# A change to a kernel

A Trainium2 kernel in Tile for eight cores. Each change is traced through the code before it is run; then its result is given, and at the end why.

## The inputs

From the reference program:

~~~python
D_MODEL = 1024
BATCH = 1
SEQ = 1024
DEPTH = 2
GRID_W = 64
CTX_LEN = 256
N_MIXERS = 2
D_INNER = D_MODEL
HEAD_DIM = 64
N_HEADS = D_INNER // HEAD_DIM
N_FGROUPS = 8
FGROUP_DIM = D_INNER // N_FGROUPS
LORA_DECAY = 64
LORA_ICLR = 64
LORA_VRES = 32
N_DIR = 2
N_TSHIFT = 6
N_FOURIER = (DEPTH + 1) // 2
N_RWKV = DEPTH // 2
RMS_EPS = 1e-6
GN_EPS = 64e-5
kernel_name = "fnet_rwkv7_sandwich_adaln_prefix_trunk"
_drawn_inputs = setup_float32
def setup_float32(seed: int = 0) -> dict:
    key = jax.random.key(0)
    ks = iter(jax.random.split(key, 40))
    nrm = lambda shape, s: jax.random.normal(next(ks), shape, jnp.float32) * s
    nv = max(N_RWKV - 1, 0)
    return {
        "x": nrm((BATCH, SEQ, D_MODEL), 1.0),
        "c": nrm((BATCH, D_MODEL), 1.0),
        "ctx": nrm((BATCH, CTX_LEN, D_MODEL), 1.0),
        "c_ctx": nrm((D_MODEL,), 1.0),
        "mod_w": nrm((DEPTH, D_MODEL, 3 * D_MODEL), D_MODEL ** -0.5),
        "mod_b": nrm((DEPTH, 3 * D_MODEL), 0.02),
        "norm_pre": 1.0 + nrm((DEPTH, D_MODEL), 0.05),
        "norm_post": 1.0 + nrm((DEPTH, D_MODEL), 0.05),
        "f_w_in": nrm((N_FOURIER, D_MODEL, 2 * D_INNER), D_MODEL ** -0.5),
        "f_w_mix": nrm((N_FOURIER, N_FGROUPS, FGROUP_DIM, FGROUP_DIM), FGROUP_DIM ** -0.5),
        "f_b_mix": nrm((N_FOURIER, D_INNER), 0.02),
        "f_w_out": nrm((N_FOURIER, D_INNER, D_MODEL), D_INNER ** -0.5),
        "r_mu": jax.random.uniform(next(ks), (N_RWKV, N_TSHIFT, D_MODEL), jnp.float32),
        "r_w_in": nrm((N_RWKV, 4, D_MODEL, D_INNER), D_MODEL ** -0.5),
        "r_w0": jax.random.uniform(next(ks), (N_RWKV, N_DIR, D_INNER), jnp.float32, minval=-3.0, maxval=0.5),
        "r_w1": nrm((N_RWKV, N_DIR, D_MODEL, LORA_DECAY), D_MODEL ** -0.5),
        "r_w2": nrm((N_RWKV, N_DIR, LORA_DECAY, D_INNER), 0.5 * LORA_DECAY ** -0.5),
        "r_a0": nrm((N_RWKV, N_DIR, D_INNER), 0.5),
        "r_a1": nrm((N_RWKV, N_DIR, D_MODEL, LORA_ICLR), D_MODEL ** -0.5),
        "r_a2": nrm((N_RWKV, N_DIR, LORA_ICLR, D_INNER), LORA_ICLR ** -0.5),
        "r_v0": nrm((nv, D_INNER), 0.5),
        "r_v1": nrm((nv, D_MODEL, LORA_VRES), D_MODEL ** -0.5),
        "r_v2": nrm((nv, LORA_VRES, D_INNER), LORA_VRES ** -0.5),
        "r_k_k": 1.0 + nrm((N_RWKV, D_INNER), 0.1),
        "r_k_a": 1.0 + nrm((N_RWKV, D_INNER), 0.1),
        "r_r_k": nrm((N_RWKV, N_HEADS, HEAD_DIM), 0.1),
        "r_ln_w": 1.0 + nrm((N_RWKV, D_INNER), 0.05),
        "r_ln_b": nrm((N_RWKV, D_INNER), 0.01),
        "r_w_out": nrm((N_RWKV, D_INNER, D_MODEL), D_INNER ** -0.5),
    }
def setup_float32(seed=0):
    import zlib
    import numpy as np
    out = dict(_drawn_inputs(seed))
    spreads = {}
    factors = {'f_b_mix': 3.676, 'r_ln_w': 2.852, 'r_ln_b': 40.768}
    for name, (base, spread) in spreads.items():
        noise = np.random.default_rng([zlib.crc32(name.encode()), seed]).standard_normal(out[name].shape)
        drawn = base * np.exp(spread * noise) if base else spread * noise
        out[name] = __import__('jax').numpy.asarray(drawn.astype(out[name].dtype))
    for name, factor in factors.items():
        out[name] = (out[name] * factor).astype(out[name].dtype)
    return out
def setup_inputs():
    return {k: jnp.asarray(v).astype(jnp.bfloat16) for k, v in setup_float32(0).items()}
~~~

## The kernel

This version passes the check below. Parts that the changes do not touch are left out, as marked.

~~~python
import numpy as np
import ml_dtypes
from concourse import bass, mybir
BF = mybir.dt.bfloat16
F32 = mybir.dt.float32
AF = mybir.ActivationFunctionType
ALU = mybir.AluOpType
AX = mybir.AxisListType
NPBF = ml_dtypes.bfloat16
G8 = [list(range(8))]
ALLAX = ("core_a", "core_b", "hbm")
D = 1024
# ... lines 13 to 18 left out
CDEC = float(np.exp(-0.5))
# ... lines 20 to 34 left out
def _consts():
    t = np.arange(1024)
    ang = 2 * np.pi * ((t[:, None] * t[None, :]) % 1024) / 1024
    cosL = np.cos(ang) / 32.0
    sinL = np.sin(ang) / 32.0
    half = np.stack([cosL[:, :512], sinL[:, :512]], axis=1)
    half = half.reshape(8, 128, 2, 512).transpose(1, 0, 2, 3)
    c512 = cosL[:, 512].reshape(8, 128).T
    tc_ = np.arange(256)
    angc = 2 * np.pi * ((tc_[:, None] * tc_[None, :]) % 256) / 256
    dc = np.stack([np.cos(angc) / 16.0, np.sin(angc) / 16.0], axis=1)
    dc = dc.reshape(8, 32, 2, 256).transpose(1, 0, 2, 3)
    cc = np.arange(128)
    a128 = 2 * np.pi * ((cc[:, None] * cc[None, :]) % 128) / 128
    chn = np.stack([np.cos(a128), -np.sin(a128)], axis=1) / np.sqrt(128.0)
    ident = np.eye(128)
    p = np.arange(128)
    same = (p[:, None] // 64) == (p[None, :] // 64)
    tri = np.zeros((128, 4, 128))
    tri[:, 0] = same & (p[:, None] <= p[None, :])
    tri[:, 1] = same & (p[:, None] < p[None, :])
    tri[:, 2] = same & (p[:, None] >= p[None, :])
# ... lines 57 to 82 stand in the diff
    nc = tc.nc
    out = outs[0]
    V, S, P, PE = nc.vector, nc.scalar, nc.gpsimd, nc.tensor
    def dump(name, ap):
        if DBG is None:
            return
        d = nc.dram_tensor("dbg_" + name, list(ap.shape), ap.dtype)
        DBG.append("dbg_" + name)
        nc.sync.dma_start(out=d[:], in_=ap)
    def tt(out, in0, in1, op, eng=None):
        return (eng or V).tensor_tensor(out=out, in0=in0, in1=in1, op=op)
    def stt(out, in0, scalar, in1, op0, op1):
        return V.scalar_tensor_tensor(out=out, in0=in0, scalar=scalar, in1=in1, op0=op0, op1=op1)
    def act(out, in_, func, **kw):
        return S.activation(out=out, in_=in_, func=func, **kw)
    def mm(out, lhsT, rhs, start=True, stop=True):
        return PE.matmul(out, lhsT, rhs, start=start, stop=stop)
# ... lines 100 to 106 left out
    with es:
        cst = es.enter_context(tc.sbuf_pool(name="cst", bufs=1))
        glob = es.enter_context(tc.sbuf_pool(name="glob", bufs=1))
        small = cst.tile([128, small_np.shape[1]], BF, name="small")
        cc2 = cst.tile([128, 2, 8], BF, name="cc2")
        nc.scalar.dma_start(out=cc2[:, 0, :], in_=ins["c"][0].rearrange("(p k) -> p k", k=8))
        nc.scalar.dma_start(out=cc2[:, 1, :], in_=ins["c_ctx"][:].rearrange("(p k) -> p k", k=8))
        o = 0
        def take(n):
            nonlocal o
            r = small[:, o:o + n]
            o += n
            return r
        idt = cst.tile([128, 128], BF, name="idt")
# ... lines 121 to 132 stand in the diff
        nc.scalar.dma_start(out=modb[:], in_=ins["mod_b"][:, :].partition_broadcast(2))
        cols = cst.tile([128, 128], F32, name="cols")
        modc = [cst.tile([128, 24, 2], F32, name=f"modc{l}") for l in range(2)]
        Aco = [cst.tile([128, 8, 2], F32, name=f"Aco{l}") for l in range(2)]
        GP = [cst.tile([128, 8, 2], F32, name=f"GP{l}") for l in range(2)]
        ov = es.enter_context(tc.sbuf_pool(name="ov", bufs=1, side="right"))
        wfu = ov.tile([128, 8, D], BF, name="wfu", offset=0)
        wfz = ov.tile([128, 8, D], BF, name="wfz", offset=16384)
        half = ov.tile([128, 8, 2, 512], BF, name="half", offset=34816)
        wfo = ov.tile([128, 8, D], BF, name="wfo", offset=34816 + 16384)
        x1 = glob.tile([128, 8, TT], F32, name="x1")
        xT = glob.tile([128, 8, TT], BF, name="xT")
        wp = tc.sbuf_pool(name="wp", bufs=1)
        wpp = wp.__enter__()
        with tc.sbuf_pool(name="l0", bufs=1) as l0:
# ... lines 148 to 155 left out
            def load(dst, src, k0, k1):
                for k in range(k0, k1):
                    nc.sync.dma_start(out=dst[:, 2 * k:2 * k + 2, :], in_=src[k * 256:(k + 1) * 256, :].rearrange("(a p) n -> p a n", p=128))
            def gate(src, *aps):
                for ap in aps:
                    sv = src
                    while len(sv.shape) < len(ap.shape):
                        sv = sv.unsqueeze(1)
                    V.tensor_copy(out=ap, in_=sv.broadcast_to(list(ap.shape)))
# ... lines 165 to 201 left out
            def fm_hat(pool, src, rs):
                xh = pool.tile([128, 8, TT], BF, name="xh")
                for g in range(2):
                    k4 = slice(4 * g, 4 * g + 4)
                    tt(xh[:, k4, 0:TL], src[:, k4, 0:TL], rs[:, 0:TL].unsqueeze(1).broadcast_to([128, 4, TL]), ALU.mult)
                tt(xh[:, :, TL:TT], src[:, :, TL:TT], rs[:, TL:TT].unsqueeze(1).broadcast_to([128, 8, TCX]), ALU.mult, eng=P)
                return xh
            def fm_mod(xh, l, dst):
                bl = lambda ap, n: ap.broadcast_to([128, 8, n])
                for g in range(2):
                    for kb in range(4 * g, 4 * g + 4):
                        if kb % 4 < 2:
                            V.tensor_scalar(out=dst[:, kb, 0:TL], in0=xh[:, kb, 0:TL], scalar1=Aco[l][:, kb, 0:1],
                                            scalar2=modc[l][:, kb, 0:1], op0=ALU.mult, op1=ALU.add)
                        else:
                            act(dst[:, kb, 0:TL], xh[:, kb, 0:TL], AF.Identity, scale=Aco[l][:, kb, 0:1], bias=modc[l][:, kb, 0:1])
                xc = xh[:, :, TL:TT]
                tt(xc, xc, bl(Aco[l][:, :, 1:2], TCX), ALU.mult, eng=P)
                tt(dst[:, :, TL:TT], xc, bl(modc[l][:, 0:8, 1:2], TCX), ALU.add, eng=P)
            with tc.psum_pool(name="ps0", bufs=1) as ps:
                sc2 = l0.tile([128, 8, 2], BF, name="sc2")
                act(sc2[:].rearrange("p k m -> p m k"), cc2[:], AF.Silu)
                pcol = ps.tile([128, 128], BF, name="pcol")
                PE.transpose(pcol[:], rows[:], ident)
                V.tensor_copy(out=cols[:], in_=pcol[:])
                def mod_send(l, ps):
                    pm = ps.tile([2, 384], F32, name="pm")
                    for kb in range(8):
                        mm(pm[:], sc2[:, kb, :], mw[l][:, kb, :], start=(kb == 0), stop=(kb == 7))
                    mine = l0.tile([2, 384], BF, name=f"mine{l}")
                    tt(mine[:], pm[:], modb[:, l, :], ALU.add)
                    with tc.collective(replica_groups=G8, shared_outs=[modall[l][:]], sems=1) as cc:
                        (recv,) = cc.sems
                        inc = cc.remote_dma_broadcast_einops(modall[l][:], mine[:], remote_sem=recv, repeat="R p f -> S p R f")
                        cc.wait_inc(recv, inc, acquire=[modall[l][:]])
                def mod_cols(l, ps):
                    pmc = ps.tile([128, 24, 2], F32, name="pmc")
                    mflat = modall[l][:].rearrange("p r f -> p (r f)")
                    for oc in range(24):
                        mm(pmc[:, oc, :], mflat[:, oc * 128:(oc + 1) * 128], ident[0:2, 0:2])
                    V.tensor_copy(out=modc[l][:], in_=pmc[:])
                    stt(Aco[l][:], modc[l][:, 8:16, :], 1.0,
                        cols[:, 8 * l:8 * l + 8].unsqueeze(2).broadcast_to([128, 8, 2]), ALU.add, ALU.mult)
                    tt(GP[l][:], modc[l][:, 16:24, :],
                       cols[:, 16 + 8 * l:24 + 8 * l].unsqueeze(2).broadcast_to([128, 8, 2]), ALU.mult)
# ... lines 247 to 249 left out
                for kb in range(8):
                    PE.transpose(pxt[:, kb, :], xin[:, kb * 128:(kb + 1) * 128], ident)
                    PE.transpose(pct[:, kb, :], cin[:, kb * 128:(kb + 1) * 128], ident[0:32, 0:32])
# ... lines 253 to 267 left out
            with tc.psum_pool(name="ps1", bufs=1) as ps, tc.psum_pool(name="ps1b", bufs=4) as psb:
# ... lines 269 to 279 left out
                with tc.collective(replica_groups=G8, shared_outs=[Ur[:]], sems=1) as cc:
                    (recv,) = cc.sems
                    inc = cc.remote_dma_broadcast_einops(Ur[:], U[:], remote_sem=recv, rearrange="R (S i) b t -> S (R i) b t")
# ... lines 283 to 293 left out
            with tc.psum_pool(name="ps2", bufs=1) as ps:
                pcw = ps.tile([128, 2, 128], F32, name="pcw")
                for a in range(2):
                    mm(pcw[:, a, :], chn[:, a, :], wmix[:])
# ... lines 298 to 300 left out
                for b in range(8):
                    PE.transpose(put[:, b, :], Ur[:, b, 0:TL], ident)
                    PE.transpose(puc[:, b, :], Ur[:, b, TL:TT], ident)
# ... lines 304 to 313 left out
                for R in range(8):
                    mm(pP[:], ut[:, R, :], half[:, R, 0, :], start=(R == 0), stop=(R == 7))
                for R in range(8):
                    mm(pQ[:], ut[:, R, :], half[:, R, 1, :], start=(R == 0), stop=(R == 7))
                for R in range(8):
                    mm(p5[:], ut[:, R, :], c512[:, R:R + 1], start=(R == 0), stop=(R == 7))
                for a in range(2):
                    for R in range(8):
                        mm(pcx[:, a, :], uc[:, R, :], dc[:, R, a, :], start=(R == 0), stop=(R == 7))
# ... lines 323 to 325 left out
                act(QT[:, 0:512], pQ[:], AF.Copy)
                V.memset(QT[:, 512:513], 0.0)
                act(QT[:, 513:1024], QT[:, 511:0:-1], AF.Copy, scale=-1.0)
                act(PQc[:], pcx[:], AF.Copy)
            with tc.psum_pool(name="ps3", bufs=1) as ps:
# ... lines 331 to 340 left out
                for g in range(0, 10, 4):
                    e = min(g + 4, 10)
                    tt(F_[:, g:e, :], pf[:, g:e, :], bmix[:].unsqueeze(1).broadcast_to([128, e - g, 128]), ALU.add)
# ... lines 344 to 346 left out
                with tc.collective(replica_groups=G8, shared_outs=[Fr[:]], sems=1) as cc:
                    (recv,) = cc.sems
                    inc = cc.remote_dma_broadcast_einops(Fr[:], F_[:], remote_sem=recv, rearrange="R (S i) b c -> S (R i) b c")
                    cc.wait_inc(recv, inc, acquire=[Fr[:]])
                for g0, g1 in ((0, 3), (3, 6), (6, 8)):
                    pz = ps.tile([128, 3, TT], F32, name="pz", bufs=3)
# ... lines 353 to 357 left out
                for bb in range(10):
                    PE.transpose(pft[:, bb, :], Fr[:, bb, :], ident)
# ... lines 360 to 371 left out
            with tc.psum_pool(name="ps4", bufs=1) as ps:
# ... lines 373 to 383 left out
                for g, (g0, g1) in enumerate(((0, 3), (3, 6), (6, 8))):
# ... lines 385 to 392 left out
                for g, (g0, g1) in enumerate(((0, 3), (3, 6), (6, 8))):
                    tt(on[:, g0:g1], pos[g][:, 0:g1 - g0], rso[:].unsqueeze(1).broadcast_to([128, g1 - g0, TT]), ALU.mult)
                    for kb in range(g0, g1):
                        stt(x1[:, kb, 0:TL], on[:, kb, 0:TL], GP[0][:, kb, 0:1], xT[:, kb, 0:TL], ALU.mult, ALU.add)
                tt(on[:, :, TL:TT], on[:, :, TL:TT], GP[0][:, :, 1:2].broadcast_to([128, 8, TCX]), ALU.mult, eng=P)
                tt(x1[:, :, TL:TT], on[:, :, TL:TT], xT[:, :, TL:TT], ALU.add, eng=P)
                dump("x1", x1[:])
        recvs = ov.tile([128, 7, 8, TT], BF, name="recvs", offset=0)
        wro = ov.tile([128, 8, D], BF, name="wro", offset=17920)
        x1tok = glob.tile([128, D], F32, name="x1tok")
        sz2 = glob.tile([128, 8, TL], BF, name="sz2")
        ov2 = es.enter_context(tc.sbuf_pool(name="ov2", bufs=1, side="right"))
        tok = ov2.tile([128, 7, 10, 128], BF, name="tok")
        K_, V_, R_ = tok[:, 0], tok[:, 1], tok[:, 6, 2:10]
        def b10(ap, n=10):
            return ap.unsqueeze(1).broadcast_to([128, n, 128])
        with tc.sbuf_pool(name="l1", bufs=1) as l1:
            wr[3] = ov.tile([128, 8, D], BF, name="wr3", offset=34816)
            wr[0] = ov.tile([128, 8, D], BF, name="wr0", offset=34816 + 16384)
# ... lines 412 to 422 left out
            with tc.sbuf_pool(name="l1h", bufs=1) as lh, tc.psum_pool(name="ps5", bufs=1) as ps:
# ... lines 424 to 426 left out
                eds = ov.tile([128, 10, 520], BF, name="eds", offset=0)
                edr = ov.tile([128, 10, 520], BF, name="edr", offset=16384)
                P.memset(eds[:], 0.0)
                P.memset(edr[:, 0], 0.0)
                P.memset(edr[:, 9], 0.0)
# ... lines 432 to 434 left out
                for e, t0, tcx in ((toup, 0, TL), (todn, 64, TT - 1)):
                    V.tensor_copy(out=e[:, 0:512].rearrange("p (k t) -> p k t", k=8), in_=h1[:, :, t0:t0 + 64])
                    V.tensor_copy(out=e[:, 512:520].unsqueeze(2), in_=h1[:, :, tcx:tcx + 1])
                with tc.collective(replica_groups=G8, shared_outs=[edr[:, 1:9]], sems=1) as cc:
                    (recv,) = cc.sems
                    inc = cc.remote_dma_broadcast_einops(edr[:, 1:9], eds[:, 1:9], remote_sem=recv, rearrange="R P S F -> S P R F")
# ... lines 441 to 448 left out
                tt(pre[:, :, 1:64], pre[:, :, 1:64], hrf[:, :, 0:63], ALU.add)
                tt(pre[:, :, 0:63], pre[:, :, 0:63], hrf[:, :, 1:64], ALU.add)
                stt(pre[:], pre[:], 0.25, hrf, ALU.mult, ALU.subtract)
# ... lines 452 to 454 left out
                tt(prc[:, :, 1:31], hc[:, :, 0:30], hc[:, :, 2:32], ALU.add)
                V.tensor_copy(out=prc[:, :, 0:1], in_=hc[:, :, 1:2])
                V.tensor_copy(out=prc[:, :, 31:32], in_=hc[:, :, 30:31])
                stt(prc[:], prc[:], 0.5, hc[:], ALU.mult, ALU.subtract)
# ... lines 459 to 462 left out
                stt(dx[:, :, 0:64], lat_(up), 0.25, prk[:, :, 0, :], ALU.mult, ALU.add)
                stt(dx[:, :, 64:128], lat_(dn), 0.25, prk[:, :, 1, :], ALU.mult, ALU.add)
                stt(dx[:, :, TL:TL + 1], up[:, 512:520].unsqueeze(2), 0.5, prc[:, :, 0:1], ALU.mult, ALU.add)
                stt(dx[:, :, TT - 1:TT], dn[:, 512:520].unsqueeze(2), 0.5, prc[:, :, 31:32], ALU.mult, ALU.add)
# ... lines 467 to 472 left out
                P.tensor_copy(out=xhi[:], in_=x1[:, :, 0:TL])
                tt(xlo[:], x1[:, :, 0:TL], xhi[:], ALU.subtract, eng=P)
                pxk = ps.tile([128, 2, 512], F32, name="pxk")
                for kb in range(8):
                    dst = pxk[:, kb // 4, (kb % 4) * 128:(kb % 4 + 1) * 128]
                    mm(dst, xhi[:, kb, :], ident, start=True, stop=False)
                    mm(dst, xlo[:, kb, :], ident, start=False, stop=True)
                act(x1tok[:], pxk[:].rearrange("p a f -> p (a f)"), AF.Copy)
            l1b = tc.sbuf_pool(name="l1b", bufs=1)
            lb = l1b.__enter__()
            send = lb.tile([128, 7, 8, TT], BF, name="send")
            def mix(m, tag, n):
                t = lb.tile([128, 8, TT], BF, name="xs", bufs=3)
                for kb in range(8):
                    stt(t[:, kb, 0:n], dx[:, kb, 0:n], cols[:, 32 + 8 * m + kb:33 + 8 * m + kb], h1[:, kb, 0:n], ALU.mult, ALU.add)
                return t
            def a2a(q0, q1):
                with tc.collective(replica_groups=G8, shared_outs=[recvs[:, q0:q1]], sems=1) as cc:
                    (recv,) = cc.sems
                    inc = cc.remote_dma_broadcast_einops(
                        recvs[:, q0:q1].rearrange("p q b t -> p (q b t)"), send[:, q0:q1].rearrange("p q b t -> p (q b t)"),
                        remote_sem=recv, rearrange="R (S i) f -> S (R i) f")
# ... lines 495 to 503 left out
            with tc.psum_pool(name="ps6", bufs=8) as ps:
# ... lines 505 to 507 left out
                def proj(q, m, slot):
                    xs = mix(m, "p", TT)
                    wv = wr[q][:].rearrange("p k (q b) -> p k b q", b=8)
                    for g0, g1 in ((0, 3), (3, 6), (6, 8)):
# ... lines 512 to 515 left out
                        act(send[:, slot, g0:g1, :], pu[:, 0:g1 - g0, :], AF.Copy)
                def to_tok(q):
                    pt = ps.tile([128, 8, 128], BF, name="pj")
                    for b in range(8):
                        PE.transpose(pt[:, b, :], recvs[:, q, b, 0:TL], ident)
                    dst = tok[:, q, 2:10, :].rearrange("p r (i b) -> p b r i", b=8)
                    src = pt[:].rearrange("p b (r i) -> p b r i", r=8)
                    if q in (0, 3, 4, 6):
                        V.tensor_copy(out=dst, in_=src)
                    else:
                        act(dst, src, AF.Copy)
                    if q < 6:
                        tk = tokc[q // 2 if q < 2 else 1][:, :, q if q < 2 else q - 2, :]
                        pt2 = ps.tile([128, 8, 128], BF, name="pj")[0:32]
                        for b in range(8):
                            PE.transpose(pt2[:, b, :], recvs[:, q, b, TL:TT], ident)
                        dst = tk.rearrange("p r (i b) -> p b r i", b=8)
                        src = pt2.rearrange("p b (r i) -> p b r i", r=8)
                        if q in (1, 2, 5):
                            V.tensor_copy(out=dst, in_=src)
                        else:
                            act(dst, src, AF.Copy)
# ... lines 538 to 545 left out
                for m, w1x, w2x, slot, c0 in ((4, w1t, w2t, 2, 0), (5, a1t, a2t, 4, 2)):
# ... lines 547 to 553 left out
                    act(hz[0:64], ph[0:64, 0:2], AF.Tanh if m == 4 else AF.Copy)
# ... lines 555 to 568 left out
                tt(km, K_, b10(kab[:]), ALU.mult, eng=P)
                tt(kc[:], K_, km, ALU.subtract, eng=P)
                act(sqk[:], kk, AF.Square)
                V.reduce_sum(out=nrm[:], in_=sqk[:].rearrange("p t (h j) -> p (t h) j", h=2), axis=AX.X)
                V.tensor_scalar(out=nrm[:], in0=nrm[:], scalar1=1e-24, scalar2=None, op0=ALU.max)
                tt(nrm[:], nrm[:], mhalf[:], ALU.pow, eng=P)
# ... lines 575 to 578 left out
                tt(kkv, kkv, nrm[:].unsqueeze(2).broadcast_to([128, 20, 64]), ALU.mult)
                xs = mix(3, "g", TL)
                for g0, g1 in ((0, 4), (4, 8)):
                    pz = ps.tile([128, 4, TL], F32, name="pj")
                    for b in range(g0, g1):
                        for kb in range(8):
                            mm(pz[:, b - g0, :], wr[3][:, kb, b * 128:(b + 1) * 128], xs[:, kb, 0:TL], start=(kb == 0), stop=(kb == 7))
                    sgz2 = lb.tile([128, 4, TL], F32, name="sgz2")
                    act(sgz2[:], pz[:], AF.Sigmoid)
                    tt(sz2[:, g0:g1, :], sgz2[:], pz[:], ALU.mult)
                to_tok(6)
            l1b.__exit__(None, None, None)
# ... lines 591 to 601 stand in the diff
            kd = ov2.tile([128, 2, 8, 128], BF, name="tokc2")
            qry = ov2.tile([128, 4, 8, 128], BF, name="tokc4")
            Qall, rrk, yb = qry[:, 0:2], qry[:, 2], qry[:, 3]
            bon = ov2.tile([128, 10, 128], BF, name="sqk")
            Dk = sc2.tile([128, 2, 10, 2], F32, name="Dk")
            yT = sc2.tile([128, 8, 128], BF, name="yT")
# ... lines 608 to 615 stand in the diff
                T0, c0 = order[n][0]
                V.memset(Sall[:, n, T0, c0], 0.0)
            def hv(ap, w, m):
                return ap.rearrange("p (g w e) -> p g w e", w=2, e=m)[:, :, w, :]
            def hvb(ap, w, m):
                return ap.rearrange("p b (g w e) -> p b g w e", w=2, e=m)[:, :, :, w, :]
            with tc.psum_pool(name="psA", bufs=2) as pA, tc.psum_pool(name="psL", bufs=4) as pL:
                pC = pT = pL
                pG = pA
                pD = pC.tile([128, 2, 10, 2], F32, name="pl")
                for n in range(2):
                    for T in range(10):
                        mm(pD[:, n, T, :], tok[:, 2 + n, T, :], ind)
                act(Dk[:], pD[:], AF.Exp, scale=-CDEC)
# ... lines 630 to 643 stand in the diff
                    rf = st.tile([128, 2, 128], BF, name=f"rf{n}")
                    ep = st.tile([128, 3, 2, 128], BF, name="ep")
                    tm = st.tile([128, 2, 2, 128], BF, name="tm")
                    pc = pC.tile([128, 2, 2, 128], F32, name="pl")
                    for kind in range(2):
                        mm(pc[:, kind], tri[:, 2 * n + kind, :], tok[:, 2 + n, Ts, :])
                    act(ep[:, 0], pc[:, 0], AF.Exp, scale=CDEC)
                    if lat:
                        act(ep[:, 1:3], pc[:], AF.Exp, scale=-CDEC)
# ... lines 653 to 655 left out
                    kdt = kd[:, n, Ta - 2:Ta] if lat else tm[:, 1]
                    tt(tm[:, 0], km[:, Ts], av, ALU.mult)
                    tt(kdt, tm[:, 0], kc[:, Ts], ALU.add)
                    tt(kf[:], kdt, ep[:, 0], ALU.mult)
                    tt(AW[:, :, 0, :], kk[:, Ts], ep[:, 2], ALU.mult)
                    tt(tm[:, 0], kk[:, Ts], av, ALU.mult)
                    tt(bf_[:], tm[:, 0], ep[:, 0], ALU.mult)
                    if lat:
                        tt(rf[:], tok[:, 6, Ts], ep[:, 1], ALU.mult)
                    yield
                    ft = st.tile([128, 2, 4, 128], BF, name=f"ft{n}")
                    ptf = pT.tile([128, 2, 4, 128], BF, name="pl")
                    for u in range(2):
                        srcs = [rf[:, u, :] if lat else None, AW[:, u, 0, :], bf_[:, u, :], kf[:, u, :]]
                        for j, s_ in enumerate(srcs):
                            if s_ is not None:
                                PE.transpose(ptf[:, u, j, :], s_, ident)
                    j0 = 0 if lat else 1
                    act(ft[:, :, j0:4], ptf[:, :, j0:4], AF.Copy)
                    rtt = st.tile([128, 2, 128], BF, name=f"rtt{n}", bufs=3)
# ... lines 676 to 786 stand in the diff
                    for j, R in enumerate(Rs):
                        if j % 2 == 0:
                            r2 = slice(R, R + 2)
                            tt(bk[:, j:j + 2], kd[:, 0, r2], kd[:, 1, r2], ALU.add)
                            tt(bk[:, j:j + 2], bk[:, j:j + 2], rrk[:, r2], ALU.mult)
                    V.reduce_sum(out=bsum[:].rearrange("p r h -> p (r h)"), in_=bk[:].rearrange("p r (h v) -> p (r h) v", h=2), axis=AX.X)
                    for j, R in enumerate(Rs):
                        if j % 2 == 0:
                            r2 = slice(R, R + 2)
                            v4 = lambda ap: ap.rearrange("p r (h v) -> p (r h) v", h=2)
                            tt(v4(bon[:, r2]), v4(V_[:, R + 2:R + 4]), bsum[:, j:j + 2].rearrange("p r h -> p (r h)").unsqueeze(2).broadcast_to([128, 4, 64]), ALU.mult, eng=P)
                            tt(bon[:, r2], bon[:, r2], b10(lnbb[:], 2), ALU.add, eng=P)
                    yield
                    mv = st.tile([128, 2, 2, nR], F32, name="mv")
                    ysq = st.tile([128, 2, nR, 64], F32, name="ysq")
                    yc = st.tile([128, nR, 128], BF, name="yc")
                    V.reduce_sum(out=mv[:, 0], in_=pqv, axis=AX.X)
                    act(ysq[:], pqv, AF.Square)
                    V.reduce_sum(out=mv[:, 1], in_=ysq[:], axis=AX.X)
                    V.tensor_scalar_mul(mv[:], mv[:], 1.0 / 64)
                    m2 = st.tile([128, 2, nR], F32, name="m2")
                    tt(m2[:], mv[:, 0], mv[:, 0], ALU.mult)
                    stt(m2[:], mv[:, 1], GN_EPS, m2[:], ALU.add, ALU.subtract)
                    tt(m2[:].rearrange("p h r -> p (h r)"), m2[:].rearrange("p h r -> p (h r)"), mhalf[:, 0:2 * nR], ALU.pow, eng=P)
                    yield
                    ych = yc[:].rearrange("p r (h v) -> p h r v", h=2)
                    for h in range(2):
                        tt(ych[:, h], pqv[:, h], mv[:, 0, h].unsqueeze(2).broadcast_to([128, nR, 64]), ALU.subtract)
                        tt(ych[:, h], ych[:, h], m2[:, h].unsqueeze(2).broadcast_to([128, nR, 64]), ALU.mult)
                    tt(yc[:], yc[:], b10(lnwb[:], nR), ALU.mult)
                    yield
                    for j, R in enumerate(Rs):
                        if j % 2 == 0:
                            tt(yb[:, R:R + 2], yc[:, j:j + 2], bon[:, R:R + 2], ALU.add)
                    p1 = pT.tile([128, 8, 128], BF, name="pl")
                    for j, R in enumerate(Rs):
                        PE.transpose(p1[:, j, :], yb[:, R, :], ident)
                    for j, R in enumerate(Rs):
                        if j % 2 == 0:
                            if j % 4:
                                act(yT[:, R:R + 2], p1[:, j:j + 2], AF.Copy)
# ... lines 828 to 849 stand in the diff
                for b in range(8):
                    PE.transpose(p2[:, b, :], yv[:, b], ident)
                V.tensor_copy(out=ysend[:, 0:4], in_=p2[:, 0:4])
                act(ysend[:, 4:8], p2[:, 4:8], AF.Copy)
            dump("Sall", Sall[:])
            with tc.collective(replica_groups=G8, shared_outs=[yrecv[:]], sems=1) as cc:
                (recv,) = cc.sems
                inc = cc.remote_dma_broadcast_einops(yrecv[:], ysend[:], remote_sem=recv, rearrange="R (S i) b c -> S (R i) b c")
                cc.wait_inc(recv, inc, acquire=[yrecv[:]])
        with tc.sbuf_pool(name="fin", bufs=1) as fi, tc.psum_pool(name="psf", bufs=1) as ps:
            pyt = ps.tile([128, 8, 128], BF, name="pyt")
            for b in range(8):
                PE.transpose(pyt[:, b, :], yrecv[:, b, :], ident)
# ... lines 863 to 878 left out
            tt(o2[:], o1[:], x1tok[:], ALU.add)
            every = fi.tile([128, 8, D], BF, name="every")
            with tc.collective(replica_groups=G8, shared_outs=[every[:]], sems=1) as cc:
                (recv,) = cc.sems
                inc = cc.remote_dma_broadcast_einops(every[:], o2[:], remote_sem=recv, repeat="R p f -> S p R f")
# ... lines 884 to 886 left out
~~~

## The check

Each version is built for the chip and then run in the instruction-level simulator with its race detector on. The run must end, and the outputs must be finite and agree with the reference within bounds. A version can fail by a data race, a semaphore race, a deadlock, NaN or inf, wrong values, a read of memory that it has not written, or a refusal by the build. The simulator fills memory that was never written with NaN and refuses most reads of bytes that still belong to an earlier tile. Tile gives a tile its slot at its first write; tiles of one tag take their slots in the order in which the code first writes them, while other ready work may be reordered; a deadlock over slots is found when the kernel is built.

## Change 1, to the kernel above

~~~diff
--- before.py
+++ after.py
@@ -57,26 +57,26 @@
     tri[:, 3] = same & (p[:, None] > p[None, :])
     q = p % 64
     j = np.arange(64)
-    same64 = (p[:, None] // 64) == (p[None, :] // 64)
-    bdm = np.zeros((128, 2, 3, 128))
-    lvl = np.zeros((128, 2, 6, 128))
-    eye = p[:, None] == p[None, :]
+    bdm = np.zeros((128, 2, 3, 64))
+    lvl = np.zeros((128, 2, 6, 64))
+    eye = q[:, None] == j[None, :]
     for n in range(2):
-        lt = (p[:, None] < p[None, :]) if n == 0 else (p[:, None] > p[None, :])
-        bdm[:, n, 0] = -1.0 * (same64 & lt)
-        bdm[:, n, 1] = same64 & (lt | eye)
-        bdm[:, n, 2] = same64 & lt
+        lt = (q[:, None] < j[None, :]) if n == 0 else (q[:, None] > j[None, :])
+        gt = (q[:, None] > j[None, :]) if n == 0 else (q[:, None] < j[None, :])
+        bdm[:, n, 0] = -1.0 * lt
+        bdm[:, n, 1] = lt | eye
+        bdm[:, n, 2] = lt
         for i in range(6):
             m = 1 << i
-            off = lt & (p[:, None] // (2 * m) == p[None, :] // (2 * m)) & (p[:, None] // m != p[None, :] // m)
-            lvl[:, n, i] = eye - 1.0 * (off if i == 0 else off.T)
+            off = (lt if i == 0 else gt) & (q[:, None] // (2 * m) == j[None, :] // (2 * m)) & (q[:, None] // m != j[None, :] // m)
+            lvl[:, n, i] = eye - 1.0 * off
     i64 = (q[:, None] == j[None, :])
     ind = np.zeros((128, 2))
     ind[:64, 0] = 1
     ind[64:, 1] = 1
     small = np.concatenate(
-        [chn.reshape(128, 256), tri.reshape(128, 512), bdm.reshape(128, 768), -ident, i64, ind,
-         c512, lvl.reshape(128, 1536)], axis=1)
+        [chn.reshape(128, 256), tri.reshape(128, 512), bdm.reshape(128, 384), -ident, i64, ind,
+         c512, lvl.reshape(128, 768)], axis=1)
     b = lambda a: np.ascontiguousarray(a).astype(NPBF)
     return b(half.reshape(128, -1)), b(dc.reshape(32, -1)), b(small), b(ident)
 def kernel(tc, ins, outs):
@@ -121,12 +121,12 @@
         ident = idt[:]
         chn = take(256).rearrange("p (a e) -> p a e", a=2)
         tri = take(512).rearrange("p (a e) -> p a e", a=4)
-        bdm = take(768).rearrange("p (n a e) -> p n a e", n=2, a=3)
+        bdm = take(384).rearrange("p (n a e) -> p n a e", n=2, a=3)
         nident = take(128)
         i64 = take(64)
         ind = take(2)
         c512 = take(8)
-        lvl = take(1536).rearrange("p (n a e) -> p n a e", n=2, a=6)
+        lvl = take(768).rearrange("p (n a e) -> p n a e", n=2, a=6)
         ones = cst.tile([128, 128], BF, name="ones")
         V.memset(ones[:], 1.0)
         modb = cst.tile([2, 2, 384], BF, name="modb")
@@ -591,11 +591,11 @@
         wp.__exit__(None, None, None)
         yrecv = glob.tile([128, 8, 128], BF, name="yrecv")
         with tc.sbuf_pool(name="sc", bufs=1) as sc2, tc.sbuf_pool(name="sct", bufs=2) as st:
-            Arr = ov.tile([128, 4, 2, 2, 2, 2, 128], BF, name="Arr", offset=0)
-            trs = ov.tile([128, 2, 3, 2, 4, 128], BF, name="trs", offset=34816)
-            Ats = ov.tile([128, 2, 3, 4, 128], BF, name="Ats", offset=34816 + 12288)
+            Arr = ov.tile([128, 4, 2, 4, 2, 64], BF, name="Arr", offset=0)
+            trs = ov.tile([128, 2, 5, 2, 4, 64], BF, name="trs", offset=34816)
+            Ats = ov.tile([128, 2, 5, 4, 64], BF, name="Ats", offset=34816 + 10240)
             MWall = ov.tile([128, 5, 2, 4, 2, 64], BF, name="MWall", offset=34816 + 18432)
-            Xis = sc2.tile([128, 2, 5, 4, 128], BF, name="Xis")
+            Xis = sc2.tile([128, 2, 5, 4, 64], BF, name="Xis")
             Gall = sc2.tile([128, 2, 10, 2, 128], BF, name="Gall")
             Hall = sc2.tile([128, 2, 10, 2, 64], BF, name="Hall")
             Sall = sc2.tile([128, 2, 10, 2, 64], BF, name="Sall")
@@ -608,8 +608,8 @@
             ysend = sc2.tile([128, 8, 128], BF, name="ysend")
             for n in range(2):
                 P.memset(Gall[:, n], 0.0)
-                V.tensor_copy(out=Ats[:, n].rearrange("p l b e -> p (l b) e"), in_=ident.unsqueeze(1).broadcast_to([128, 12, 128]))
-                V.tensor_copy(out=Xis[:, n].rearrange("p l b e -> p (l b) e"), in_=ident.unsqueeze(1).broadcast_to([128, 20, 128]))
+                V.tensor_copy(out=Ats[:, n].rearrange("p l b e -> p (l b) e"), in_=i64.unsqueeze(1).broadcast_to([128, 20, 64]))
+                V.tensor_copy(out=Xis[:, n].rearrange("p l b e -> p (l b) e"), in_=i64.unsqueeze(1).broadcast_to([128, 20, 64]))
             order = [[(T, c) for T in range(10) for c in range(2)],
                      [(T, c) for T in (1, 0) + tuple(range(9, 1, -1)) for c in (1, 0)]]
             for n in range(2):
@@ -630,14 +630,18 @@
                 tt(rrk, R_, b10(rkb[:], 8), ALU.mult, eng=P)
                 gate(Dk[:, 0, 0, 0:1], wro[:, 0:8:2, 0:1])
                 load(wro, ins["r_w_out"][0], 0, 4)
+                quads = [(h, c, slice(h * 64, h * 64 + 64), slice(c * 64, c * 64 + 64)) for h in range(2) for c in range(2)]
+                chs = [slice(0, 64), slice(64, 128)]
+                pairs_done = set()
+                steps = [0, 0]
                 def pair(k, n):
                     lat = k > 0
                     Ta = 2 * k if (n == 0 or k == 0) else 10 - 2 * k
                     Ts = slice(Ta, Ta + 2)
                     lo, hi = (0, 1) if n == 0 else (1, 0)
-                    Tm = trs[:, n, k % 3, 0]
-                    TT_ = trs[:, n, k % 3, 1]
-                    At = Ats[:, n, k % 3]
+                    Tm = trs[:, n, k, 0]
+                    TT_ = trs[:, n, k, 1]
+                    At = Ats[:, n, k]
                     AW = st.tile([128, 2, 2, 128], BF, name=f"AW{n}", bufs=3)
                     bf_ = st.tile([128, 2, 128], BF, name=f"bf{n}", bufs=3)
                     kf = st.tile([128, 2, 128], BF, name=f"kf{n}", bufs=3)
@@ -676,111 +680,116 @@
                     if lat:
                         P.tensor_copy(out=rtt[:], in_=ft[:, :, 0])
                     yield
-                    Ak = st.tile([128, 4, 128], BF, name="Ak")
+                    Ak = st.tile([128, 4, 64], BF, name="Ak", bufs=3)
+                    pa = pA.tile([128, 2, 2, 4, 64], F32, name="pa")
+                    f0 = 0 if lat else 1
                     for u in range(2):
-                        pa = pA.tile([128, 2, 4, 128], F32, name="pa")
-                        for h in range(2):
-                            hs = slice(h * 64, h * 64 + 64)
-                            if lat:
-                                mm(pa[:, h, 0:2], ft[hs, u, 3, :], ft[hs, u, 0:2, :])
-                                mm(pa[:, h, 2:4], ft[hs, u, 2, :], ft[hs, u, 0:2, :])
-                            else:
-                                mm(pa[:, h, 1], ft[hs, u, 3, :], ft[hs, u, 1, :])
-                                mm(pa[:, h, 3], ft[hs, u, 2, :], ft[hs, u, 1, :])
-                        V.copy_predicated(At[:, 2 * u:2 * u + 2], bdm[:, n, 2:3].bitcast(mybir.dt.uint16).broadcast_to([128, 2, 128]), pa[:, :, 3])
-                        act(Ak[:, 2 * u:2 * u + 2], pa[:, :, 1], AF.Copy)
-                        tt(Ak[:, 2 * u:2 * u + 2], Ak[:, 2 * u:2 * u + 2], bdm[:, n, 0:1].broadcast_to([128, 2, 128]), ALU.mult, eng=P)
-                        tt(TT_[:, 2 * u:2 * u + 2], At[:, 2 * u:2 * u + 2], lvl[:, n, 0:1].broadcast_to([128, 2, 128]), ALU.mult)
-                        if lat:
-                            tt(Arr[:, k - 1, n, u], pa[:, :, 0:4:2], bdm[:, n, 1].unsqueeze(1).unsqueeze(1).broadcast_to([128, 2, 2, 128]), ALU.mult)
-                        yield
-                    pl = pL.tile([128, 4, 128], F32, name="pl")
+                        for j in range(2):
+                            for h, c, hs, cs_ in quads:
+                                mm(pa[cs_, h, u, 2 * j + f0:2 * j + 2], ft[hs, u, 3 - j, cs_], ft[hs, u, f0:2, cs_])
+                    pav = pa[:].rearrange("p h u a e -> p (h u) a e")
+                    yield
+                    V.copy_predicated(At, bdm[:, n, 2:3].bitcast(mybir.dt.uint16).broadcast_to([128, 4, 64]), pav[:, :, 3])
+                    act(Ak[:], pav[:, :, 1], AF.Copy)
+                    tt(TT_, At, lvl[:, n, 0:1].broadcast_to([128, 4, 64]), ALU.mult)
+                    tt(Ak[:], Ak[:], bdm[:, n, 0:1].broadcast_to([128, 4, 64]), ALU.mult, eng=P)
+                    yield
+                    if lat:
+                        tt(Arr[:, k - 1, n], pav[:, :, 0:4:2], bdm[:, n, 1].unsqueeze(1).unsqueeze(1).broadcast_to([128, 4, 2, 64]), ALU.mult)
+                    pl = pL.tile([128, 4, 64], F32, name="pl")
                     for b in range(4):
-                        mm(pl[:, b], TT_[:, b], ident)
+                        for cs_ in chs:
+                            mm(pl[cs_, b], TT_[cs_, b], i64[cs_])
                     act(Tm, pl[:], AF.Copy)
                     yield
-                    pl = pL.tile([128, 4, 2, 64], F32, name="pl")
+                    pl = pL.tile([128, 4, 64], F32, name="pl")
                     for b in range(4):
-                        u, h = b // 2, b % 2
-                        mm(pl[:, b, 1], Ak[:, b], V_[:, Ta + u, h * 64:h * 64 + 64])
-                    act(AW[:, :, 1, :].rearrange("p u (h e) -> p u h e", h=2), pl[:, :, 1].rearrange("p (u h) e -> p u h e", u=2), AF.Copy)
+                        h, u = b // 2, b % 2
+                        for cs_ in chs:
+                            mm(pl[cs_, b], Ak[cs_, b], V_[cs_, Ta + u, h * 64:h * 64 + 64])
+                    act(AW[:, :, 1, :].rearrange("p u (h e) -> p h u e", h=2), pl[:].rearrange("p (h u) e -> p h u e", h=2), AF.Copy)
                     for lv in range(1, 6):
                         m = 1 << lv
                         Xi = Xis[:, n, lv - 1]
-                        px = pL.tile([128, 4, 2, 64], F32, name="pl")
+                        px = pL.tile([128, 4, 32], F32, name="pl")
                         for b in range(4):
-                            mm(px[:, b, 0], At[:, b], hv(Tm[:, b], lo, m))
-                        tt(hvb(Xi, lo, m), px[:, :, 0].rearrange("p b (g e) -> p b g e", e=m),
-                           hv(lvl[:, n, lv], lo, m).unsqueeze(1).broadcast_to([128, 4, 64 // m, m]), ALU.mult)
+                            for cs_ in chs:
+                                mm(px[cs_, b], At[cs_, b], hv(Tm[cs_, b], lo, m))
+                        tt(hvb(Xi, lo, m), px[:].rearrange("p b (g e) -> p b g e", e=m),
+                           hv(lvl[:, n, lv], lo, m).unsqueeze(1).broadcast_to([128, 4, 32 // m, m]), ALU.mult)
                         yield
-                        pt_ = pL.tile([128, 4, 2, 64], F32, name="pl")
+                        pt_ = pL.tile([128, 2, 4, 32], F32, name="pl")
                         for b in range(4):
-                            mm(pt_[:, b, 1], Xi[:, b], hv(TT_[:, b], hi, m))
+                            for cs_ in chs:
+                                mm(pt_[cs_, 1, b], Xi[cs_, b], hv(TT_[cs_, b], hi, m))
                             if lv < 5:
-                                mm(pt_[:, b, 0], TT_[:, b], hv(Xi[:, b], lo, m))
+                                for cs_ in chs:
+                                    mm(pt_[cs_, 0, b], TT_[cs_, b], hv(Xi[cs_, b], lo, m))
                         if lv < 5:
-                            act(hvb(Tm, lo, m), pt_[:, :, 0].rearrange("p b (g e) -> p b g e", e=m), AF.Copy)
-                        act(hvb(TT_, hi, m), pt_[:, :, 1].rearrange("p b (g e) -> p b g e", e=m), AF.Copy)
+                            act(hvb(Tm, lo, m), pt_[:, 0].rearrange("p b (g e) -> p b g e", e=m), AF.Copy)
+                        act(hvb(TT_, hi, m), pt_[:, 1].rearrange("p b (g e) -> p b g e", e=m), AF.Copy)
                         yield
                     pm_ = pL.tile([128, 4, 2, 64], F32, name="pl")
                     for b in range(4):
-                        u, h = b // 2, b % 2
-                        mm(pm_[:, b], TT_[:, b], AW[:, u, :, h * 64:h * 64 + 64])
+                        h, u = b // 2, b % 2
+                        for cs_ in chs:
+                            mm(pm_[cs_, b], TT_[cs_, b], AW[cs_, u, :, h * 64:h * 64 + 64])
                     MW = MWall[:, k, n]
                     act(MW, pm_[:], AF.Copy)
                     yield
                     pg = pG.tile([128, 2, 512], F32, name="pa")
                     gv = lambda c, w, u: pg[:, c, w * 128 + u * 64:w * 128 + u * 64 + 64]
-                    quads = [(h, c, slice(h * 64, h * 64 + 64), slice(c * 64, c * 64 + 64)) for h in range(2) for c in range(2)]
                     for u in range(2):
                         for h, c, hs, cs_ in quads:
                             mm(gv(c, 1, u)[hs], kf[cs_, u, hs], V_[cs_, Ta + u, hs], start=True, stop=False)
                         for h, c, hs, cs_ in quads:
-                            mm(gv(c, 1, u)[hs], bf_[cs_, u, hs], MW[cs_, 2 * u + h, 1, :], start=False, stop=True)
+                            mm(gv(c, 1, u)[hs], bf_[cs_, u, hs], MW[cs_, 2 * h + u, 1, :], start=False, stop=True)
                         for h, c, hs, cs_ in quads:
                             mm(gv(c, 0, u)[hs], nident[cs_, cs_], i64[cs_, :], start=True, stop=False)
                         for h, c, hs, cs_ in quads:
-                            mm(gv(c, 0, u)[hs], MW[cs_, 2 * u + h, 0, :], bf_[cs_, u, hs], start=False, stop=True)
+                            mm(gv(c, 0, u)[hs], MW[cs_, 2 * h + u, 0, :], bf_[cs_, u, hs], start=False, stop=True)
                     if lat:
                         for u in range(2):
-                            for h in range(2):
-                                hs = slice(h * 64, h * 64 + 64)
-                                mm(pg[hs, 0, 256 + u * 128:384 + u * 128], MW[:, 2 * u + h, 0, :], Arr[:, k - 1, n, u, h, 1, :])
+                            for h, c, hs, cs_ in quads:
+                                mm(pg[hs, c, 256 + u * 64:320 + u * 64], MW[cs_, 2 * h + u, 0, :], Arr[cs_, k - 1, n, 2 * h + u, 1, :])
+                    yield
                     for h in range(2):
                         hs = slice(h * 64, h * 64 + 64)
                         act(Gall[hs, n, Ts, :, hs].rearrange("p u c e -> p c u e"), pg[hs, :, 0:128].rearrange("p c (u e) -> p c u e", u=2), AF.Copy, scale=-1.0)
                     tt(Hall[:, n, Ts].rearrange("p u c e -> p c u e"), pg[:, :, 128:256].rearrange("p c (u e) -> p c u e", u=2),
                        Dk[:, n, Ts].rearrange("p u c -> p c u").unsqueeze(3).broadcast_to([128, 2, 2, 64]), ALU.mult)
                     if lat:
-                        tt(Qall[:, n, Ta - 2:Ta], rtt[:], pg[:, 0, 256:512].rearrange("p (u t) -> p u t", u=2), ALU.subtract)
-                    yield
-                    for step in range(4 * k, min(4 * k + 4, 19)):
+                        tt(Qall[:, n, Ta - 2:Ta].rearrange("p u (c t) -> p c u t", c=2), rtt[:].rearrange("p u (c t) -> p c u t", c=2),
+                           pg[:, :, 256:384].rearrange("p c (u t) -> p c u t", u=2), ALU.subtract)
+                    pairs_done.add((k, n))
+                def chain(n):
+                    for step in range(19):
+                        while (step // 4, n) not in pairs_done:
+                            yield
                         T, c = order[n][step]
                         T2, c2 = order[n][step + 1]
                         pss = pL.tile([128, 64], F32, name="pl")
                         mm(pss[:], Gall[:, n, T, c], Sall[:, n, T, c])
                         stt(Sall[:, n, T2, c2], pss[:], Dk[:, n, T, c:c + 1], Hall[:, n, T, c], ALU.mult, ALU.add)
+                        steps[n] = step + 1
                         yield
                 def kidx(n, T):
                     k = T // 2 if (n == 0 or T < 2) else (10 - T + T % 2) // 2
                     return k, T % 2
                 def outs_of(Rs):
                     nR = len(Rs)
-                    pq = pA.tile([128, 2, 4, 128], F32, name="pa")
-                    pqv = pq[:].rearrange("p h a e -> p h (a e)")[:, :, 0:64 * nR].rearrange("p h (r v) -> p h r v", v=64)
+                    pq = pA.tile([128, 2, 512], F32, name="pa")
+                    pqv = pq[:][:, :, 0:64 * nR].rearrange("p h (r v) -> p h r v", v=64)
                     for j, R in enumerate(Rs):
                         T = R + 2
-                        for h in range(2):
-                            hs = slice(h * 64, h * 64 + 64)
-                            dst = pqv[:, h, j]
-                            for n in range(2):
-                                k, u = kidx(n, T)
-                                mm(dst, Arr[:, k - 1, n, u, h, 1, :], MWall[:, k, n, 2 * u + h, 1, :], start=(n == 0), stop=False)
-                                mm(dst, Arr[:, k - 1, n, u, h, 0, :], V_[:, T, hs], start=False, stop=False)
-                            for n in range(2):
-                                for c in range(2):
-                                    cs_ = slice(c * 64, c * 64 + 64)
-                                    mm(dst[cs_], Qall[hs, n, R, cs_], Sall[hs, n, T, c], start=False, stop=(n == 1))
+                        for n in range(2):
+                            k, u = kidx(n, T)
+                            for h, c, hs, cs_ in quads:
+                                mm(pqv[cs_, h, j], Arr[cs_, k - 1, n, 2 * h + u, 1, :], MWall[cs_, k, n, 2 * h + u, 1, :], start=(n == 0), stop=False)
+                            for h, c, hs, cs_ in quads:
+                                mm(pqv[cs_, h, j], Arr[cs_, k - 1, n, 2 * h + u, 0, :], V_[cs_, T, hs], start=False, stop=False)
+                            for h, c, hs, cs_ in quads:
+                                mm(pqv[cs_, h, j], Qall[hs, n, R, cs_], Sall[hs, n, T, c], start=False, stop=(n == 1))
                     yield
                     bk = st.tile([128, nR, 128], BF, name="bk")
                     bsum = st.tile([128, nR, 2], F32, name="bsum")
@@ -828,22 +837,24 @@
                             else:
                                 V.tensor_copy(out=yT[:, R:R + 2], in_=p1[:, j:j + 2])
                     yield
-                gens = [(k, pair(k, n)) for k in range(5) for n in range(2)]
-                ygens = [(3, outs_of((2, 3, 4, 5))), (4, outs_of((0, 1, 6, 7)))]
+                gens = [pair(k, n) for k in range(5) for n in range(2)]
+                ygens = [(15, outs_of((2, 3, 4, 5))), (19, outs_of((0, 1, 6, 7)))]
                 active = []
+                chains = [chain(0), chain(1)]
                 rnd = 0
-                while gens or active or ygens:
+                while gens or active or ygens or chains:
                     if gens and len(active) < 6 and rnd % 2 == 0:
                         active.append(gens.pop(0))
                     for y in list(ygens):
-                        if all(k > y[0] for k, _ in gens + active):
+                        if min(steps) >= y[0]:
                             ygens.remove(y)
-                            active.append((9, y[1]))
-                    for g in list(active):
-                        try:
-                            next(g[1])
-                        except StopIteration:
-                            active.remove(g)
+                            active.append(y[1])
+                    for lst in (chains, active):
+                        for g in list(lst):
+                            try:
+                                next(g)
+                            except StopIteration:
+                                lst.remove(g)
                     rnd += 1
                 p2 = pT.tile([128, 8, 128], BF, name="pl")
                 yv = yT[:].rearrange("p s t -> p (s t)").rearrange("p (q b) -> p b q", b=8)
~~~

### Trace

1. Hunks in order.
   - Constants: `bdm` and `lvl` shrink from 128 to 64 columns; `small` is concatenated with 384 and 768.
   - `take`: the same two counts.
   - Buffers: `Arr`, `trs`, `Ats` and `Xis` get 64-wide blocks, and `trs`/`Ats` get five slots instead of three.
   - Init: identities come from `i64`.
   - `pair`: slot `k`, `Ak` with bufs=3, `pa` as `[128,2,2,4,64]`, 64-row matmuls, block index `2 * h + u`, and the recurrence removed.
   - `chain(n)`, `pairs_done` and `steps` are new.
   - `outs_of`: 64-row matmuls.
   - Driver: chains run first, and the output generators are gated on 15 and 19.

2. Constant packing. The order is chn 256, tri 512, bdm 2·3·64=384, -ident 128, i64 64, ind 2, c512 8, lvl 2·6·64=768. The `take` calls ask for 256, 512, 384, 128, 64, 2, 8, 768. They agree.

3. Are the masks the diagonal blocks of the old ones? With q = p%64, `lt` is q<j for n=0, as before inside a block. For i≥1 the old `off.T` reverses the comparison, and the block tests are symmetric, so `gt` with the same tests is equal. `eye` is q==j. Closed.

4. Do the overlays fit? `Arr` is 4·2·4·2·64·2 = 8192 bytes, below `wro` at 17920. `trs` is 2·5·2·4·64·2 = 10240, ending where `Ats` starts. `Ats` is 2·5·4·64·2 = 5120, ending at 34816+15360, below `MWall` at 34816+18432. `Xis` shrinks. `Ats` and `Xis` each need 5·4 = 20 identity blocks per n, and both copies give 20.

5. `pa` is 2·2·4·64·4 = 4096 bytes, and the h step is 2048, so h selects the bank. Lat: j=0 writes 0:2 from `ft[...,3]`, j=1 writes 2:4 from `ft[...,2]`, both with rhs `ft[hs,u,0:2,cs_]` of shape [64,2,64]. k=0: f0=1, so entries 1 and 3 are written from ft 1. `copy_predicated` reads 3 and `Ak` reads 1, while `Arr` reads 0 and 2 only if lat. Nothing unwritten is read. Row tile h always writes bank h, so no two row tiles meet in a bank there. GpSimd's multiply has `Ak` and `bdm`, both in SBUF.

6. Block index. `pav` merges (h u), giving 2h+u. The AW copy maps `(h u)` to `p u (h e) -> p h u e`. `MW`, `Arr` and `pm_` all use 2h+u, and V uses `Ta + u` with head columns h. Consistent.

7. The level recursion. `hv` on 64 columns gives 64/(2m) groups of m, 32 columns in all: lv=1 has m=2 and 16 groups, lv=3 has m=8 and 4, lv=5 has m=32 and 1. `px` is [128,4,32] and the mask broadcast is `[128, 4, 32 // m, m]`. `pt_` half 0 is written and read only for lv<5. The hi columns of `Xi` keep the identity of the init. Same-n pairs share `Xis[:, n, lv-1]`: write in one segment, read in the next, while the following same-n pair is at least four rounds behind. No clobber.

8. Can 64-row matmuls in one `pl` bank collide? Row tile c writes output partitions `cs_`: partitions 0-63 or 64-127. The Trainium skill's PSUM page states the conflict per bank and 32-partition quadrant, and that different column tiles may use one bank. These are different column tiles in disjoint quadrants. `start=True` clears bits only in the quadrants written, and each group in `pl` is one matmul, so no partial sum is lost.

9. `pg`: banks are c and row tiles are c for gv, and the new `pg[hs, c, 256 + u * 64:320 + u * 64]` keeps this. Columns reach 384 of 512. The earlier groups have closed when its start clears bits. Product: MW[cs_]ᵀ (t by feature) times Arr[cs_] gives feature by t in chunk c. `Qall` as `p u (c t) -> p c u t` receives exactly that.

10. `outs_of` deserves more care: bank h, partitions `cs_`, with row tile c for MW and V, then row tile h for `Qall[hs...]`. For (h,c)=(0,1), V runs on row tile 1 into bank 0 upper half and Qall on row tile 0 into the same bytes. Can they be in flight together? Issue order is V(0,0), V(0,1), V(1,0), V(1,1), Q(0,0), Q(0,1). V(1,1) needs row tile 1 after V(0,1), and Q(0,0) starts after V(1,1), so a whole row-tile stream separates them. For (1,0): V on row 0, then Q(0,0) and Q(0,1) also on row 0, before Q(1,0) on row 1. Going to n=1, M(0,1) on row 1 follows Q(0,1) on row 0 with M(0,0) on row 0 between; M(1,0) on row 0 follows Q(1,0) on row 1 with Q(1,1) and M(0,1) on row 1 between. The skill's TensorE page says matmuls start and end in program order. This spacing separates them, though no semaphore does; a stricter checker is a residual risk.

11. Accumulation there: only MW at n=0 has start=True. Its region j finishes before j+1 clears the same bank and quadrant, and all other writes add. Sums are right.

12. Chain readiness. Step s waits for (s//4, n). n=0, k covers T=2k,2k+1, steps 4k..4k+3; n=1, k=1 covers 8,9, which are steps 4-7. The last step 18 needs k=4 and writes `Sall` of `order[n][19]`. Gate 15: T=4..7 needs `Sall` up to position 15, written by step 14, for n=1 too (T=4 at 14,15). Arr, MW and Qall need k=3, which step 14 implies. Gate 19 covers T=2,3,8,9 and k=4.

13. Slots. With the visible yields a pair has 18 segments: bf_/kf are written in 0 and last read in 16, `rtt` in 1 and 17, `pa` lives in 2-4, `pg` in 16-17. Starts fall in rounds 0,2,..10, then 18,20,22,24. Pair 6 writes kf0 in round 18 against pair 0's read in 16. `rtt` of pair 8 comes in 23 against pair 2's read in 21. In round 22 pair 3's `pg` and pair 6's `pa` fill both "pa" slots; pair 6 then reads its last and pair 7 allocates. `Ak` lives in 3-5, so two pairs at most under three slots. The first `pq` comes about round 41, after pair 9's reads of `pg`. PSUM is 2·2+4 = 8 banks. Lines 653-655 are left out; they do not alter the pair order.

14. Does the driver end? Pairs never wait on chains, chains wait only on pairs, and outputs wait on `steps`, which reach 19. It ends.

15. No certain fault was found. The riskiest new access is the change of row tile on one `pq` bank in `outs_of`, closed by the quad order of step 10. The forecast is a pass, with a PSUM conflict as the main alternative.

Verdict before the run: it passes the check (chance of passing: 81 in 100).

### Result

The version failed with a data race.

~~~text
concourse.bass_interp.WorkerRaceCondition: Worker process crashed during simulation: 1 (exit code 1), 2 (exit code 1), 3 (exit code 1), 4 (exit code 1), 5 (exit code 1), 6 (exit code 1), 7 (exit code 1), 8 (exit code 1)
Worker 1 raised bass_rust.PsumBankConflict: PSUM bank conflict (core 0): PE WRITE(pa_4285) and the earlier PE WRITE(pa_4285) both use PSUM bank 0, partitions 64-95, and nothing orders them: the earlier instruction is PE instruction #5774 and engine PE is only synchronized with PE instructions through #5686. PSUM collision: two Tensor Engine matmuls from different row tiles (stationary operands at SBUF partitions 64 and 0, tiling mode 64x64) write the same PSUM bank quadrant (partitions 64-127 and 64-127) without ordering. The PE array runs different row tiles of one tiling mode concurrently; o [cut]
Prior Instruction I-4291 :  PE Matmult out=[dt.float32@pa_4285_set+65536:[[1024, 64], [1, 64]]] in=[dt.bfloat16@tok_753_set+575232:[[8960, 64], [1, 64]], dt.bfloat16@Arr_1505_set+263168:[[4096, 64], [1, 64]]] start_tensor_calc=False stop_tensor_calc=False tile_size=(64, 64) tile_position=(64, 64) ldweights=False  layer=timed_kernel
Current Instruction I-4295 :  PE Matmult out=[dt.float32@pa_4285_set+65536:[[1024, 64], [1, 64]]] in=[dt.bfloat16@Sall_1512_set+576:[[2560, 64], [1, 64]], dt.bfloat16@tokc4_1514_set+320:[[4096, 64], [1, 64]]] start_tensor_calc=False stop_tensor_calc=False tile_size=(64, 64) tile_position=(0, 64) ldweights=False  layer=timed_kernel
Prior Instruction Traceback:
File "kernel.py", line 855, in kernel
next(g)
File "kernel.py", line 790, in outs_of
mm(pqv[cs_, h, j], Arr[cs_, k - 1, n, 2 * h + u, 0, :], V_[cs_, T, hs], start=False, stop=False)
File "kernel.py", line 99, in mm
return PE.matmul(out, lhsT, rhs, start=start, stop
~~~

## Trying a fix

Step 10 named this pair and wrongly closed it by issue order. I-4291 is the `V_` matmul for h=0, c=1: stationary rows at 64, tile position (64, 64). I-4295 is the `Qall` matmul for the same h and c: stationary rows at 0, position (0, 64). Both write `pqv[cs_, 0, j]`, bank 0, and PE is synchronized only through #5686, before #5774. The message is cut after "concurrently; o". The change's `cs_` stationary slices set it off: `MW` and `V_` now use row tile c, while `Qall[hs]` keeps row tile h. For h≠c the tiles differ, at n=1 in reverse too. A repair can put a semaphore between the two kinds. A copy to SBUF supplies it and keeps every 64-row matmul. `pa`, `pg` and the `pl` tiles keep one row tile per bank quadrant.

~~~diff
--- before.py
+++ after.py
@@ -788,7 +788,14 @@
                                 mm(pqv[cs_, h, j], Arr[cs_, k - 1, n, 2 * h + u, 1, :], MWall[cs_, k, n, 2 * h + u, 1, :], start=(n == 0), stop=False)
                             for h, c, hs, cs_ in quads:
-                                mm(pqv[cs_, h, j], Arr[cs_, k - 1, n, 2 * h + u, 0, :], V_[cs_, T, hs], start=False, stop=False)
+                                mm(pqv[cs_, h, j], Arr[cs_, k - 1, n, 2 * h + u, 0, :], V_[cs_, T, hs], start=False, stop=(n == 1))
+                    ysum = st.tile([128, 2, nR, 64], F32, name="ysum")
+                    act(ysum[:], pqv, AF.Copy)
+                    for j, R in enumerate(Rs):
+                        T = R + 2
+                        for n in range(2):
                             for h, c, hs, cs_ in quads:
-                                mm(pqv[cs_, h, j], Qall[hs, n, R, cs_], Sall[hs, n, T, c], start=False, stop=(n == 1))
+                                mm(pqv[cs_, h, j], Qall[hs, n, R, cs_], Sall[hs, n, T, c], start=(n == 0), stop=(n == 1))
+                    tt(ysum[:], ysum[:], pqv, ALU.add)
+                    pqv = ysum[:]
                     yield
                     bk = st.tile([128, nR, 128], BF, name="bk")
~~~

The copy waits for the `MW` and `V_` matmuls and reads both banks. The first `Qall` write to a bank must wait for that read, so the row tiles no longer meet; n=0 starts a fresh sum and the fp32 add joins the parts. `ysum` takes 2048 bytes in each of two buffers, 4096, while `Xis` alone gave back 5120. No PSUM slot is added. A wrong value or race in code not yet reached is the remaining risk. Chance of passing: 85 in 100.

The patched version passed the check.

The run confirms the cause: with the copy to `ysum` between the two kinds of matmul, the conflict is gone and the values agree. It does not show a chip's behaviour, as the patched version was not run on one. The patch cures the fault and keeps the change's 64-row matmuls. It gives up the single PSUM sum: the `Qall` matmuls wait for the copy, and 4096 bytes of SBUF go to `ysum`. A semaphore between the two kinds is one repair and not the only one: row tiles that write to different PSUM banks do not meet either.

## Why change 1 failed

The deciding rule is in the message and in the Trainium skill's PSUM page: different row tiles may not access one bank at the same time, and software must order them. Before the change the Arr products of `outs_of` were full-height matmuls, and only its `Qall` matmuls used 64-row tiles, always h in bank h.

A chip can be harmed: that page measured error 1004 at four or more fp32 columns per matmul, and these write 64. Whether they overlap at this spacing is not run.

The trace in hindsight. Step 10 went wrong. It found the pair, then closed it with "a whole row-tile stream separates them" and with the rule that matmuls start and end in program order. Distance in issue order is not an ordering between row tiles, which the Trainium skill's tensor engine page has starting about 4 ns apart. The removed code was the hint: its Arr products, such as `Arr[:, k - 1, n, u, h, 1, :]`, used all 128 rows.

Step 10 also admitted "though no semaphore does" and called it a residual risk; step 15 repeated the false closure. The patched version puts a read of the bank between the two kinds, which is the wait that the step missed.

Step 8 holds for the `pl` tiles: there row tile c writes only partitions `cs_`. Step 5 holds too, with row tile h in bank h.

To carry over. When full-height matmuls are split into 64-row ones, list for every PSUM bank and quadrant the tiling mode and the row tile (the stationary operand's start partition) of each write, and count two different row tiles of one mode without a wait or an explicit drain between as a conflict, however many matmuls of that mode stand between them in program order.
